# A change to a kernel

A Trainium2 kernel in Tile. Each change is traced through the code before it is run; then its result is given, and at the end why.

## The inputs

From the reference program:

~~~python
D_MODEL = 1024
BATCH = 1
SEQ = 1024
DEPTH = 2
DEC_BATCH = 8
DEC_SEQ = 8
PAST_LEN = 1024
PAGE_SIZE = 128
N_META = 16
N_EVEN = (DEPTH + 1) // 2
N_ODD = DEPTH // 2
D_SSM = D_MODEL // 2
SSM_GROUP = 16
N_SSM_GROUPS = D_SSM // SSM_GROUP
SSM_STATE = 64
HEAD_DIM = 64
N_Q_HEADS = (D_MODEL // 2) // HEAD_DIM
N_KV_HEADS = 2
GQ = N_Q_HEADS // N_KV_HEADS
D_Q = N_Q_HEADS * HEAD_DIM
D_KV = N_KV_HEADS * HEAD_DIM
D_IN_MIX = D_SSM + D_Q + 2 * D_KV
D_OUT_MIX = D_SSM + D_Q
WINDOW = 128
BLOCK = 128
N_BUCKETS = 32
MAX_DISTANCE = 128
CONV_DIM = D_MODEL
CONV_WIDTH = 31
D_FF = 2816
FFN_CONV_WIDTH = 3
EPS = 1e-6
NEG_INF = -1e30
kernel_name = 'hybrid_s5_swa_conformer_decode_step'
_first_inputs = setup_inputs
_narrow_inputs = setup_inputs
~~~

The reference program's inputs, by name, type and shape:

~~~text
x_prompt: float32 [1, 1024, 1024]
x_sample: float32 [8, 8, 1024]
state_ssm_re: float32 [1, 8, 32, 64]
state_ssm_im: float32 [1, 8, 32, 64]
cache_swa_k: float32 [1, 8, 128, 2, 64]
cache_swa_v: float32 [1, 8, 128, 2, 64]
state_conv: float32 [1, 8, 30, 1024]
state_ffn: float32 [2, 8, 2, 2816]
meta_tokens: float32 [16, 1024]
g_mix: float32 [2, 1024]
g_ffn: float32 [2, 1024]
g_final: float32 [1024]
w_in_mix: float32 [1, 1024, 1280]
ssm_lambda_re: float32 [1, 32, 64]
ssm_lambda_im: float32 [1, 32, 64]
ssm_log_step: float32 [1, 32]
ssm_b_re: float32 [1, 32, 64, 16]
ssm_b_im: float32 [1, 32, 64, 16]
ssm_c_re: float32 [1, 32, 16, 64]
ssm_c_im: float32 [1, 32, 16, 64]
ssm_d: float32 [1, 512]
ssm_w_glu: float32 [1, 512, 512]
ssm_b_glu: float32 [1, 512]
rel_bias: float32 [32, 8]
attn_sinks: float32 [1, 8]
w_out_mix: float32 [1, 1024, 1024]
conv_w_pw1: float32 [1, 1024, 2048]
conv_w_dw: float32 [1, 31, 1024]
conv_b_dw: float32 [1, 1024]
conv_ln_g: float32 [1, 1024]
conv_ln_b: float32 [1, 1024]
conv_w_pw2: float32 [1, 1024, 1024]
ffn_w_up: float32 [2, 1024, 5632]
ffn_w_conv: float32 [2, 3, 2816]
ffn_b_conv: float32 [2, 2816]
ffn_w_down: float32 [2, 2816, 1024]
~~~

## The kernel

This version passes the check below. Parts that the changes do not touch are left out, as marked.

~~~python
import math
from contextlib import ExitStack
import numpy as np
import concourse.bass as bass
import concourse.tile as tile
from concourse import mybir
from concourse._compat import with_exitstack
from concourse.masks import make_identity
F32 = mybir.dt.float32
F32R = mybir.dt.float32r
AF = mybir.ActivationFunctionType
OP = mybir.AluOpType
# ... lines 13 to 15 left out
P = 128
D = 1024
KT = D // P
# ... lines 19 to 30 left out
NK = 138
NKP = 130
GROUPS = (6, 6, 5, 5)
NRAW = 4
NSPL = 5
# ... lines 36 to 44 stand in the diff
        self.n = n
        self.c = n // 2
        self.np = np_
        self.col0 = col0
        self.toks = [0, 128, 256, 384, n - 128]
class Weights:
    def __init__(self, nk, dma):
        self.nk = nk
        self.dma = dma
        n = -(-nk // 4)
        size = -(-nk // n)
        self.cuts = [(i * size, min(size, nk - i * size)) for i in range(n)]
# ... lines 57 to 62 left out
class Pair:
    def __init__(self, a, b):
        self.units = [a, b]
class Unit:
    def __init__(self, w, act, s, epi):
        self.w = w
        self.act = act
        self.s = s
        self.epi = epi
def dap(t, off, dims):
    return bass.AP(tensor=t.tensor, offset=t.offset + off, ap=dims)
class Trunk:
    def __init__(self, ctx, tc, a, o, stop=None, dbg=None):
        self.ctx, self.tc, self.nc = ctx, tc, tc.nc
        self.a, self.o = a, o
        self.A = Stream("A", 528, 528, 0)
# ... lines 79 to 84 stand in the diff
        tc, ctx = self.tc, self.ctx
        mk = lambda name, bufs=1, **k: ctx.enter_context(
            tc.tile_pool(name=name, bufs=bufs, reuse_waits="tile", **k))
        self.dram = ctx.enter_context(tc.tile_pool(name="dram", bufs=1, space=DRAM))
        self.psu = ctx.enter_context(tc.tile_pool(name="psu", bufs=3, space=PSUM))
        self.psb = ctx.enter_context(tc.tile_pool(name="psb", bufs=2, space=PSUM))
# ... lines 91 to 94 left out
        self.wraw = mk("wraw", NRAW)
# ... lines 96 to 98 left out
        f = lambda name, shape: self.dram.tile(shape, F32, name=name, tag=name)
        self.uD = f("uD", [512, 8 * NK])
        self.mD = f("mD", [P, 32 * P])
# ... lines 102 to 104 left out
        self.yD = f("yD", [512, 8 * NK])
# ... lines 106 to 108 left out
        self.bD = f("bD", [8, P, 384])
    def right(self, name, bufs=1):
        return self.tc.alloc_tile_pool(name=name, bufs=bufs, side="right", reuse_waits="tile")
    def t_tile(self, cols=600, name="tt"):
        while self.later and self.nt - min(x[1] for x in self.later) > NT - 3:
            self.tick()
        self.nt += 1
        return self.tr.tile([P, 600], F32, tag="t", name=name)[:, :cols]
    def small(self, shape, name="sm"):
        return self.tiny.tile(shape, F32, tag="s", name=name, padded_shape=[P, 16])
    def bank(self, name="bk"):
        return self.psb.tile([P, 512], F32, tag="b", name=name)
    def xtile(self, s, k):
        return (self.xA if s is self.A else self.xB)[:, k, :]
    def actpair(self, kind, k, n, rows=P):
        hi = self.act.tile([P, 576], F32R, tag=f"{kind}{k}h", name=f"{kind}{k}h")
        lo = self.act.tile([P, 576], F32R, tag=f"{kind}{k}l", name=f"{kind}{k}l")
        return hi[:, :n], lo[:, :n]
    def chain(self, *stages, mark=None):
        mark = self.nt if mark is None else mark
# ... lines 129 to 153 left out
    def wblock(self, w2d, r0, nk, c0):
        def dma(raw, k0, n):
            r = r0 + k0 * P
            self.nc.sync.dma_start(raw[:, :n, :], w2d[r:r + n * P, c0:c0 + P].rearrange("(k p) m -> p k m", p=P))
        return Weights(nk, dma)
# ... lines 159 to 166 left out
    def wblock_oattn(self, m):
        w = self.a["w_out_mix"][0]
        def dma(raw, k0, n):
            for h in range(2):
                r0 = 512 + h * 256
                self.nc.sync.dma_start(raw[h * HD:(h + 1) * HD, :4, :],
                                       w[r0:r0 + 256, m * P:(m + 1) * P].rearrange("(k p) m -> p k m", p=HD))
        return Weights(4, dma)
# ... lines 175 to 187 left out
            raw = self.wraw.tile([P, 4, P], F32, tag="raw", name="raw")
# ... lines 189 to 212 left out
    def mm(self, units):
# ... lines 214 to 222 left out
        nk = units[0].w.nk
# ... lines 224 to 241 left out
    def pump(self):
        self.tick()
        for ent in list(self.bg):
            ent[2] += 0.5 * ent[1]
            while ent[2] >= 1:
                ent[2] -= 1
                try:
                    next(ent[0])
                except StopIteration:
                    self.bg.remove(ent)
                    break
    def add_bg(self, gen, rate=1.0):
        self.bg.append([gen, rate, 0.0])
# ... lines 255 to 272 left out
        ps = self.psu.tile([P, 2, 512], F32, tag="u", name="psum_s")
# ... lines 274 to 280 left out
        ps = self.psu.tile([P, 2, 512], F32, tag="u", name="psum_r")
# ... lines 282 to 299 left out
    def sq_acc(self, s, m, st):
        nc = self.nc
        if m == 0:
            st["acc"] = self.tr.tile([P, 576], F32, tag=f"acc{s.name}", name="acc", bufs=1)[:, :s.n]
# ... lines 304 to 308 left out
    def norm(self, s, gcol, kind, st, wait=4):
        for _ in range(wait):
# ... lines 311 to 313 left out
        for _ in range(5):
# ... lines 315 to 320 left out
    def start_norm(self, s, gname, g0, kind, st):
        st["h"] = []
        self.add_bg(self.norm(s, self.pc[gname] + g0, kind, st), 2)
    def epi_res(self, s, m, st=None):
        def epi(ps):
            nc = self.nc
            x = self.xtile(s, m)
            nc.vector.tensor_tensor(x.rearrange("p (a b) -> p a b", a=2), ps[:, :, :s.c],
                                    x.rearrange("p (a b) -> p a b", a=2), op=OP.add)
            if st is not None:
                self.chain(lambda: None, lambda: self.sq_acc(s, m, st))
        return epi
    def constants(self):
# ... lines 334 to 337 left out
        self.pt = c.tile([P, 512], F32, name="pt", tag="pt")
# ... lines 339 to 346 left out
    def load_x(self, s):
        nc, a = self.nc, self.a
        xp, xs, meta = a["x_prompt"][0], a["x_sample"].rearrange("b t d -> (b t) d"), a["meta_tokens"]
        kind = "a" if s is self.A else "y"
# ... lines 351 to 366 left out
    def take_x(self, s, wait):
# ... lines 368 to 373 left out
        rows = self.xrow
        ssq = self.const.tile([P, 2, 5], F32, name="ssq" + s.name, tag="ssq" + s.name)
        for t, off in enumerate(s.toks):
            lo = 512 if t == 4 else off
            hi = min(off + P, s.n)
            for hf in range(2):
                v = rows[2 * t + hf]
                junk = self.t_tile(512, "junk")
                nc.scalar.activation(junk, v, AF.Square, accum_out=ssq[:, hf, t:t + 1])
                ps = self.bank("xps") if s is self.B else self.psu.tile([P, 2, 512], F32, tag="u", name="xps")[:, hf]
# ... lines 384 to 392 left out
        for _ in range(wait):
# ... lines 394 to 397 left out
        out = self.h0A if s is self.A else self.h0B
        for k in range(KT):
            self.make_h(s, R, self.pc["g_mix"], "a" if s is self.A else "y", k, out)
            yield
    def load_params(self):
        nc, a = self.nc, self.a
        rows = [("g_mix", 16), ("g_ffn", 16), ("g_final", 8), ("ssm_b_glu", 4), ("ssm_d", 4),
                ("ffn_b_conv", 44), ("conv_b_dw", 8), ("conv_ln_g", 8), ("conv_ln_b", 8),
                ("ffn_w_conv", 132), ("conv_w_dw", 248)]
        self.pc = {}
# ... lines 408 to 410 left out
        for name, n in rows:
            self.pc[name] = r
            done = 0
            while done < n:
                take = min(n - done, P - r % P)
                nc.gpsimd.dma_start(self.pst[r % P:r % P + take, r // P, :],
                                    dap(a[name], done * P, [[P, take], [1, P]]))
# ... lines 418 to 433 stand in the diff
        if s is self.A:
            return self.xa.tile([P, KT, 552], F32, name="xA", tag="xA")
        return self.xb.tile([P, KT, 576], F32, name="xB", tag="xB")
    def spill(self, s):
        t, d = (self.xA, self.xaD) if s is self.A else (self.xB, self.xbD)
        self.nc.sync.dma_start(d.rearrange("p (k n) -> p k n", k=KT), t)
    def reload(self, s):
        t = self.area(s)[:, :, :s.n]
        d = self.xaD if s is self.A else self.xbD
        for h in range(2):
            self.nc.sync.dma_start(t[:, 4 * h:4 * h + 4], d.rearrange("p (k n) -> p k n", k=KT)[:, 4 * h:4 * h + 4])
        if s is self.A:
            self.xA = t
        else:
            self.xB = t
# ... lines 449 to 475 left out
    def prep_loads(self):
        nc, a, pp = self.nc, self.a, self.prep
        self.bt = pp.tile([P, 2, 16, 16], F32, name="bt", tag="bt")
        self.prow = pp.tile([P, 2, 4, 9, 16], F32, name="rows", tag="ee").rearrange("p a b c d -> p (a b c d)")[:16]
        rows = self.prow[:, :3 * P + 2]
# ... lines 481 to 497 left out
    def s5_prep1(self):
# ... lines 499 to 501 left out
        rows = self.prow
        V.tensor_copy(rows[:, 2 * P:3 * P].rearrange("p (g q) -> p g q", g=2),
                      rows[:, 3 * P:3 * P + 2].unsqueeze(2).to_broadcast([16, 2, 64]))
        ps = self.bank("psp")
# ... lines 506 to 510 left out
        lr, li, ls, dt, th, t1, t2, nn, dec, cs, sn, cre, cim, ar, ai, den = (pl[:, i, :] for i in range(16))
# ... lines 512 to 541 left out
        V.tensor_tensor(t1, ar, lr, op=OP.mult)
        V.tensor_tensor(t2, ai, li, op=OP.mult)
        V.tensor_tensor(t1, t1, t2, op=OP.add)
        V.tensor_tensor(cre, t1, den, op=OP.mult)
        yield
        V.tensor_tensor(t1, ai, lr, op=OP.mult)
        V.tensor_tensor(t2, ar, li, op=OP.mult)
        V.tensor_tensor(t1, t1, t2, op=OP.subtract)
        V.tensor_tensor(cim, t1, den, op=OP.mult)
        yield
    def s5_rot(self):
# ... lines 553 to 578 left out
        for _ in range(3):
# ... lines 580 to 598 left out
        for j in range(4):
            g4 = slice(4 * j, 4 * j + 4)
            tt = pp.tile([P, 2, 4, 9, 16], F32, name="tj", tag="tj")
            t1 = tz[:, 0:576].rearrange("p (g q b) -> p g q b", g=4, q=9)
# ... lines 603 to 611 left out
    def s5_prep(self):
# ... lines 613 to 658 left out
        ps = self.bank("psh")
# ... lines 660 to 664 left out
        for j in range(4):
# ... lines 666 to 683 left out
            y1 = self.t_tile(512, "y1").rearrange("p (g s c) -> p g s c", g=4, s=8)
            y2 = self.t_tile(512, "y2").rearrange("p (g s c) -> p g s c", g=4, s=8)
# ... lines 686 to 699 left out
            z = self.t_tile(240, "kz")
            V.memset(z[:, 0:112], 0.0)
            nc.scalar.copy(z[:, 112:240], ps[:, 0:P])
            dcol = self.pc["ssm_d"] + j
            V.scalar_tensor_tensor(z[:, 112:128], mask16, self.pt[:, dcol:dcol + 1], z[:, 112:128],
                                   op0=OP.mult, op1=OP.add)
            for s in range(8):
                nc.sync.dma_start(dap(self.mD, s * 16 * 4096 + 8 * j * P, [[P, 8], [4096, 16], [1, P]]),
                                  z[:, 112 - 16 * s:240 - 16 * s])
            yield
            for ri in range(2):
# ... lines 711 to 714 left out
                xf = self.t_tile(512, "xf")
                nc.scalar.copy(xf, ps)
                nc.sync.dma_start(dap(self.xfD, ri * 16 * P + 4 * j * P, [[32 * P, P], [1, 512]]), xf)
                yield
    def s5_main(self, gA):
# ... lines 720 to 750 stand in the diff
            for ri, ps in ((0, pr), (1, pi)):
                for gl in range(2):
                    for g2 in range(2):
                        nc.tensor.matmul(ps[g2 * 64:(g2 + 1) * 64, gl * NK:(gl + 1) * NK],
                                         xf[:, ri, gl, g2 * 64:(g2 + 1) * 64], u[:, 2 * gl + g2, :],
                                         start=True, stop=True)
            vr = pr[:, :2 * NK].rearrange("p (g k) -> p g k", g=2)
            vi = pi[:, :2 * NK].rearrange("p (g k) -> p g k", g=2)
            co, si = T[:, 0, :, 1:NKP + 1], T[:, 1, :, 1:NKP + 1]
            t1 = self.t_tile(2 * NKP, "t1").rearrange("p (g k) -> p g k", g=2)
            t2 = self.t_tile(2 * NKP, "t2").rearrange("p (g k) -> p g k", g=2)
            V.tensor_tensor(X[:, 0], vr[:, :, :NKP], co, op=OP.mult)
            V.tensor_tensor(t2, vr[:, :, :NKP], si, op=OP.mult)
            V.tensor_tensor(X[:, 1], vi[:, :, :NKP], co, op=OP.mult)
            V.tensor_tensor(t1, vi[:, :, :NKP], si, op=OP.mult)
            nc.scalar.copy(self.xs[:, 0, 2 * i:2 * i + 2, :], vr[:, :, NKP:NK])
            nc.scalar.copy(self.xs[:, 1, 2 * i:2 * i + 2, :], vi[:, :, NKP:NK])
            V.tensor_tensor(X[:, 1], X[:, 1], t2, op=OP.subtract)
            V.tensor_tensor(X[:, 0], X[:, 0], t1, op=OP.add)
        def stage2(i):
            T, X, H = t_(i), x_(i), h_(i)
            g0 = 2 * i
            for ri in range(2):
                for gl in range(2):
                    V.tensor_tensor_scan(X[:, ri, gl], self.r8[:, g0 + gl:g0 + gl + 1].to_broadcast([P, NKP]),
                                         X[:, ri, gl], 0.0, op0=OP.mult, op1=OP.add)
            t1 = self.t_tile(2 * NKP, "d1").rearrange("p (g k) -> p g k", g=2)
            t2 = self.t_tile(2 * NKP, "d2").rearrange("p (g k) -> p g k", g=2)
            co, si = T[:, 0, :, 1:NKP + 1], T[:, 1, :, 1:NKP + 1]
            hr, hi = H[:, 0, :, 1:NKP + 1], H[:, 1, :, 1:NKP + 1]
            V.memset(H[:, :, :, 0:1], 0.0)
            V.tensor_tensor(hr, co, X[:, 0], op=OP.mult)
            V.tensor_tensor(t2, si, X[:, 0], op=OP.mult)
            V.tensor_tensor(hi, co, X[:, 1], op=OP.mult)
            V.tensor_tensor(t1, si, X[:, 1], op=OP.mult)
            V.tensor_tensor(hi, hi, t2, op=OP.add)
            V.tensor_tensor(hr, hr, t1, op=OP.subtract)
            V.tensor_copy(self.hf[:, :, g0:g0 + 2], H[:, :, :, NKP])
            for ri in range(2):
                V.tensor_copy(H[:, ri, :, NKP:NK], self.h0[:, ri, :, g0:g0 + 2].rearrange("p b g -> p g b"))
        def stage3(i, g2, ys):
            u, m1, E, H = u_(i), m_(i), e_(i), h_(i)
# ... lines 793 to 810 left out
        for _ in range(4):
# ... lines 812 to 815 left out
        for i in range(10):
# ... lines 817 to 820 left out
            if i < 8:
                stage1(i)
                load(i + 2, xf_, self.xfD, P)
                yield
            if i >= 2:
                ys = self.t_tile(4 * NK, "ys").rearrange("p (g k) -> p g k", g=4)
# ... lines 827 to 829 left out
            if i >= 2:
                load_u(i + 2)
                load_m(i)
                load(i, e_, self.eD, P)
# ... lines 834 to 837 left out
            if i in (4, 6, 8):
                while self.nq < 4:
                    yield
                yr = self.s5_read(self.A, i // 2 - 2, "a", 0)
            if i in (5, 7, 9):
                self.s5_gelu(self.A, yr, i // 2 - 2, "a", 0, gA)
                yield
        yr = self.s5_read(self.A, 3, "a", 0)
        hs = self.t_tile(256, "hs").rearrange("p (r b g) -> p r b g", r=2, b=8)
        w = self.t_tile(256, "hw").rearrange("p (r b g) -> p r b g", r=2, b=8)
# ... lines 848 to 854 left out
        for _ in range(3):
            yield
        self.s5_gelu(self.A, yr, 3, "a", 0, gA)
        yield
        ps = self.bank("sps")
# ... lines 860 to 862 left out
        so = self.t_tile(512, "so")
        nc.scalar.copy(so[:, :256], ps[:, :256])
        nc.scalar.copy(so[:16, 256:512], ps[:16, 256:512])
# ... lines 866 to 872 stand in the diff
        y = y.rearrange("p (t k) -> p t k", t=8)
        self.nc.sync.dma_start(y, dap(self.yD, j * P * 8 * NK + s.col0 // 8, [[8 * NK, P], [NK, 8], [1, kk]]))
        return y
    def s5_gelu(self, s, y, j, kind, k0, out):
        nc = self.nc
        gt = self.t_tile(s.n, "gt")
        nc.scalar.activation(gt.rearrange("p (k t) -> p k t", t=8), y.rearrange("p t k -> p k t"),
                             AF.Gelu_apprx_tanh)
        hi, lo = self.actpair(kind, k0 + j, s.n)
# ... lines 882 to 906 stand in the diff
                             start=True, stop=True)
# ... lines 908 to 920 stand in the diff
            t = self.t_tile(s.n, "qst")
            self.nc.scalar.copy(t.rearrange("p (a b) -> p a b", a=2), ps[:, :, :s.c])
            self.nc.sync.dma_start(self.qD[j, :, s.col0:s.col0 + s.n], t)
# ... lines 924 to 928 left out
    def epi_v(self, s):
        def epi(ps):
            t = self.t_tile(s.n, "vst")
            self.chain(lambda: self.nc.scalar.copy(t.rearrange("p (a b) -> p a b", a=2), ps[:, :, :s.c]),
                       lambda: None, lambda: self.v_rows(s, t))
# ... lines 934 to 940 stand in the diff
            nc.tensor.transpose(ps[:, b * P:(b + 1) * P], vt[:, off + b * P:off + (b + 1) * P], self.ident)
        vtok = ap.tile([P, 4, P], F32, name="v" + s.name, tag="v" + s.name)
        nc.scalar.copy(vtok.rearrange("p a b -> p (a b)"), ps)
        if s is self.A:
# ... lines 945 to 953 left out
    def softmax_rows(self, pt, nq, nh, nk, sink, nsink):
        nc = self.nc
        V = nc.vector
        mx = self.small([P, 4], "mx")[:nq, :nh]
        V.tensor_reduce(mx, pt, axis=AX.X, op=OP.max)
        nm = self.small([P, 4], "nm")[:nq, :nh]
        V.scalar_tensor_tensor(nm, mx, -1.0, nsink[:nq], op0=OP.mult, op1=OP.min)
        es = self.small([P, 4], "es")[:nq, :nh]
        V.tensor_tensor(es, sink[:nq], nm, op=OP.add)
        sm = self.small([P, 4], "smx")[:nq, :nh]
        for h in range(nh):
            nc.scalar.activation(pt[:, h, :], pt[:, h, :], AF.Exp, bias=nm[:, h:h + 1], accum_out=sm[:, h:h + 1])
        nc.scalar.activation(es, es, AF.Exp)
        return sm, es
    def softmax_fin(self, pt, nh, sm, es):
        V = self.nc.vector
        V.tensor_tensor(sm, sm, es, op=OP.add)
        V.reciprocal(sm, sm)
        for h in range(nh):
# ... lines 973 to 986 stand in the diff
        for _ in range(4):
            yield
        n = len(todo)
        for i in range(n + 2):
            if i >= 2:
                (c0, nq, kc0, nk, bcol, vsegs, oc), kv = todo[i - 2]
                d = live[i - 2]
                d["PT"] = []
                for k, (vt, ko, m) in enumerate(vsegs):
                    ps = self.bank("tps")
# ... lines 997 to 1003 stand in the diff
            if 0 <= i - 1 < n:
                d = live[i - 1]
                self.softmax_fin(d["P"], 4, *d["s"])
                yield
            if i < n:
# ... lines 1009 to 1015 stand in the diff
                    for hh in range(2):
                        nc.tensor.matmul(v[:, hh, :], q[hs, 2 * pr + hh, :], self.kT[hs, kc0:kc0 + nk],
                                         start=True, stop=True)
                    h0 = 4 * kv + 2 * pr
                    V.scalar_tensor_tensor(pt[:, 2 * pr:2 * pr + 2, :], v, HD ** -0.5,
                                           self.bias[:nq, h0:h0 + 2, bcol:bcol + nk], op0=OP.mult, op1=OP.add)
                    if pr == 0:
                        yield
                sl = slice(4 * kv, 4 * kv + 4)
                sm, es = self.softmax_rows(pt, nq, 4, nk, self.sink[:, sl], self.nsink[:, sl])
                live[i] = {"P": pt, "s": (sm, es)}
                if kv == 0:
                    load_q(i // 2 + 1)
                yield
            if i >= 2:
                (c0, nq, kc0, nk, bcol, vsegs, oc), kv = todo[i - 2]
                hs = slice(64 * kv, 64 * kv + 64)
                d = live.pop(i - 2)
                ps = self.bank("ops")
                v = ps.rearrange("p (h k) -> p h k", h=4)[hs, :, :nq]
                for k, (vt, ko, m) in enumerate(vsegs):
                    nc.tensor.matmul(v, vt[:m, hs], d["PT"][k], start=(k == 0), stop=(k == len(vsegs) - 1))
# ... lines 1038 to 1045 stand in the diff
        for b in range(1, 4):
            c0 = 16 + b * P
            tasks.append((c0, P, c0 - P, 256, 0, [(vA[:, b - 1], 0, P), (vA[:, b], P, P)], c0))
        yield from self.attn_blocks(tasks, at)
        yield from self.split_at(self.A, st, "a", 4)
    def split_at(self, s, st, kind, k0):
        for j in range(4):
            hi, lo = self.actpair(kind, k0 + j, s.n)
            self.split(st["at"][:, j, :s.n], hi, lo, then=lambda p=(hi, lo): st["atp"].append(p))
            yield
# ... lines 1056 to 1061 stand in the diff
        vA, vB, vt = self.vA, self.vB, self.vsT
        nc.sync.dma_start(dap(self.o["swa_v_p"], 0, [[P, P], [1, P]]), vB[:, 3])
        tasks = []
# ... lines 1065 to 1068 left out
        yield from self.attn_blocks(tasks, at)
        ps = self.bank("kps")
# ... lines 1071 to 1073 left out
        so = self.t_tile(384, "so")
        nc.scalar.copy(so[:, :P], ps[:, :P])
        nc.scalar.copy(so[:64, P:384], ps[:64, P:384])
        nc.sync.dma_start(dap(self.o["swa_k_p"], 0, [[P, P], [1, P]]), so[:, :P])
        for nm, cch, c0 in (("swa_k_s", "cache_swa_k", P), ("swa_v_s", "cache_swa_v", 2 * P)):
# ... lines 1079 to 1085 stand in the diff
            kc = SB[:, 2 * grp, :512].rearrange("p (b d) -> p b d", b=4)
            vc = SB[:, 2 * grp + 1, :512].rearrange("p (b d) -> p b d", b=4)
            nc.sync.dma_start(kc, dap(a["cache_swa_k"], grp * 4 * P * P, [[P, P], [P * P, 4], [1, P]]))
            nc.sync.dma_start(vc, dap(a["cache_swa_v"], grp * 4 * P * P, [[P, P], [P * P, 4], [1, P]]))
# ... lines 1090 to 1097 left out
        for grp in range(2):
            kc = kcs[grp]
            kt = SB[:, 4 + grp, :544].rearrange("p (b k) -> p b k", b=4)
            vn = SB[:8, 6 + grp, :512].rearrange("p (b d) -> p b d", b=4)
# ... lines 1102 to 1113 left out
            kts.append(kt)
            vns.append(vn)
            yield
# ... lines 1117 to 1123 stand in the diff
                ps = self.bank("sps")
                for b in range(4):
                    bb = 4 * grp + b
                    nc.tensor.matmul(ps[32 * b:32 * b + 32, :136], qs[hs, bb, :], kt[hs, b, :],
                                     start=True, stop=True)
                nc.vector.scalar_tensor_tensor(pt[:, kv, :], ps[:, :136], HD ** -0.5, self.bias_s[:, kv, :],
                                               op0=OP.mult, op1=OP.add)
            sums.append(self.softmax_rows(pt, P, 2, 136, self.sink_s, self.nsink_s))
            pts.append(pt)
# ... lines 1133 to 1136 left out
        for grp in range(2):
            pt = pts[grp]
            ps = self.bank("tps")
# ... lines 1140 to 1146 stand in the diff
            yield
        for grp in range(2):
            t, vc, vn = trs[grp], vcs[grp], vns[grp]
            ps = self.bank("ops")
            for kv in range(2):
                hs = slice(64 * kv, 64 * kv + 64)
                for b in range(4):
                    out = ps[hs, 32 * b:32 * b + 32]
                    nc.tensor.matmul(out, vc[:, b, hs], t[:, kv, 32 * b:32 * b + 32], start=True, stop=False)
                    nc.tensor.matmul(out, vn[:, b, hs], t[:8, 2 + kv, 32 * b:32 * b + 32], start=False, stop=True)
            nc.scalar.copy(at[:, :, 512 + 32 * grp:544 + 32 * grp].rearrange("p j (b t) -> p j b t", b=4),
                           ps[:, :P].rearrange("p (b j t) -> p j b t", b=4, j=4))
            yield
    def epi_u(self, s, j):
        def epi(ps):
# ... lines 1162 to 1164 left out
            us = self.t_tile(s.n, "us").rearrange("p (s k) -> p s k", s=8)
            dst = us.rearrange("p s (a k) -> p a k s", a=2)
# ... lines 1167 to 1169 left out
            nc.sync.dma_start(dap(self.uD, j * P * 8 * NK + s.col0 // 8, [[8 * NK, P], [NK, 8], [1, kk]]), us)
        return epi
    def epi_glu(self, s, m, g, kind, k0, out):
        def epi(ps):
            nc = self.nc
            th = self.t_tile(s.n, "th")
            nc.scalar.activation(th.rearrange("p (a b) -> p a b", a=2), ps[:, :, :s.c], AF.Tanh,
                                 bias=self.hbglu[:, m:m + 1], scale=0.5)
            t = self.t_tile(s.n, "ya")
            hi, lo = g[m]
            nc.vector.tensor_tensor(t, hi.bitcast(F32), lo.bitcast(F32), op=OP.add)
            nc.vector.scalar_tensor_tensor(t, th, 1.0, t, op0=OP.add, op1=OP.mult)
            ohi, olo = self.actpair(kind, k0 + m, s.n)
            self.split(t, ohi, olo, scale=0.5, then=lambda: out.append((ohi, olo)))
        return epi
    def ffn(self, layer, s, h, st):
# ... lines 1186 to 1253 left out
    def load_fstate(self, layer):
        nc, a = self.nc, self.a
        st = self.fst
# ... lines 1257 to 1260 left out
        for _ in range(8):
            yield
        ps = self.bank("fps")
# ... lines 1264 to 1270 left out
        for _ in range(3):
            yield
        ps = self.bank("fps")
# ... lines 1274 to 1283 left out
    def pw1(self, s, h, st):
        w = self.a["conv_w_pw1"][0]
        items = []
# ... lines 1287 to 1316 left out
    def conv_prepare(self, s):
# ... lines 1318 to 1330 left out
        for _ in range(8):
            yield
        for b in range(DB):
            st = sts[b // 4][:120, (b % 4) * 256:(b % 4 + 1) * 256]
# ... lines 1335 to 1345 left out
        for _ in range(8):
# ... lines 1347 to 1363 left out
    def conv_bg(self, s, st, per=1):
# ... lines 1365 to 1367 left out
        area = self.area(s)
# ... lines 1369 to 1393 left out
        for _ in range(3):
# ... lines 1395 to 1412 left out
        for _ in range(4):
# ... lines 1414 to 1416 left out
        for _ in range(5):
# ... lines 1418 to 1444 left out
    def final_out(self, s, st, fast=False):
        nc = self.nc
        gc = self.pc["g_final"]
        self.flush()
        r = self.tok_sums(s, st["acc"])
        for k in range(KT):
            x = self.xtile(s, k)
            nc.vector.tensor_scalar(x, x, self.pt[:, gc + k:gc + k + 1], None, op0=OP.mult)
            if not fast and k % 4 == 3:
                yield
        for t, off in enumerate(s.toks):
            ot = self.cpool.tile([P, D], F32, tag="ot", name="ot", bufs=2)
# ... lines 1457 to 1467 left out
            if s is self.A:
                r0, dst = {0: (16, yp[0:112]), 4: (112, yp[496:512])}.get(t, (0, yp[off - 16:off + 112]))
            else:
                r0, dst = (64, ysm) if t == 4 else (0, yp[512 + off:640 + off])
            nc.sync.dma_start(dst, ot[r0:r0 + dst.shape[0]])
            if not fast:
                yield
    def build(self):
        nc, a, tc = self.nc, self.a, self.tc
        A, B = self.A, self.B
        self.pools()
        self.ctx.enter_context(tc.manual_schedule())
        items = []
        add = items.append
        bg = lambda g, r: (lambda: self.add_bg(g(), r))
        self.h0A, self.h0B = [], []
        win = a["w_in_mix"][0]
        w2 = a["conv_w_pw2"][0]
        wg = a["ssm_w_glu"][0]
        wo = a["w_out_mix"][0]
# ... lines 1488 to 1505 stand in the diff
            self.attn = tc.alloc_tile_pool(name="attn", bufs=1, reuse_waits="tile")
            self.kT = self.attn.tile([P, 1104], F32, name="kT", tag="kT")
# ... lines 1508 to 1511 left out
            self.load_to(NRAW)
            self.prep_loads2()
# ... lines 1514 to 1529 stand in the diff
            ks = [Unit(self.wblock(win, 0, KT, 1024), h, s, self.epi_k(s)),
                  Unit(self.wblock(win, 0, KT, 1152), h, s, self.epi_v(s))]
# ... lines 1532 to 1539 stand in the diff
                    yield
                yr = self.s5_read(B, j, "y", 4)
                for _ in range(4):
                    yield
                self.s5_gelu(B, yr, j, "y", 4, gB)
# ... lines 1545 to 1571 stand in the diff
        ups, tail = self.ffn(0, A, (lambda: nstA["h"]), pA)
        items += ups
        add(self.drain_bg)
        items += tail[:2]
        def after_attn():
            for _ in self.split_at(B, atB, "a", 0):
                self.tick()
            self.reload(B)
            self.attn2.release()
            self.attn.release()
            self.cpool = self.right("cpool")
# ... lines 1583 to 1585 left out
            self.add_bg(self.load_fstate(0), 1)
        add(after_attn)
        items += tail[2:]
        obs = [Unit(self.wblock_oattn(m), (lambda: atB["atp"]), B, self.epi_res(B, m, pB)) for m in range(KT)]
        add(lambda: self.start_norm(A, "g_mix", KT, "y", pA))
        items += obs
        cA, cB = {}, {}
        def start_conv(s, st, rate):
            self.spill(s)
            st["zp"] = []
            self.add_bg(self.conv_bg(s, st), rate)
        add(lambda: [None for _ in self.conv_prepare(A)])
        pw = self.pw1(A, (lambda: pA["h"]), cA)
        add(lambda: self.start_norm(B, "g_ffn", 0, "a", pB))
        items += pw[:2] + [lambda: start_conv(A, cA, RA)] + pw[2:]
        qA, qB = {}, {}
        ups, tail = self.ffn(0, B, (lambda: pB["h"]), qB)
        items += ups
        items += [lambda: cA.update(go=1)] + tail[:2] + [lambda: self.add_bg(self.store_fstate(0), 1)] + tail[2:]
        p2 = [Unit(self.wblock(w2, 0, KT, m * P), (lambda: cA["zp"]), A, self.epi_res(A, m, qA)) for m in range(KT)]
        add(lambda: self.start_norm(B, "g_mix", KT, "y", qB))
        add(lambda: self.add_bg(self.conv_prepare(B), 1))
        items += p2
        pw = self.pw1(B, (lambda: qB["h"]), cB)
        add(lambda: self.start_norm(A, "g_ffn", KT, "a", qA))
        items += pw[:2] + [lambda: start_conv(B, cB, RB)] + pw[2:]
        add(lambda: self.add_bg(self.store_cstate(), 1))
        rA, rB = {}, {}
        ups, tail = self.ffn(1, A, (lambda: qA["h"]), rA)
        items += ups
        items += [lambda: cB.update(go=1)] + tail[:4]
# ... lines 1617 to 1629 left out
        for _ in self.final_out(B, zB, fast=True):
# ... lines 1631 to 1665 left out
    for name, shape in _OUTS:
# ... lines 1667 to 1671 left out
~~~

## The check

Each version is built for the chip and then run in the instruction-level simulator with its race detector on. The run must end, and the outputs must be finite and agree with the reference within bounds. A version can fail by a data race, a semaphore race, a deadlock, NaN or inf, wrong values, a read of memory that it has not written, or a refusal by the build. The simulator fills memory that was never written with NaN and refuses most reads of bytes that still belong to an earlier tile. Tile gives a tile its slot at its first write; tiles of one tag take their slots in the order in which the code first writes them, while other ready work may be reordered; a deadlock over slots is found when the kernel is built.

## Change 1, to the kernel above

~~~diff
--- before.py
+++ after.py
@@ -36,9 +36,9 @@
 NT = 5
 NB = 2
 R5 = 1.0
-RT = 1.5
+RT = 1.0
 RA = 1.0
-RB = 1.0
+RB = 0.9
 class Stream:
     def __init__(self, name, n, np_, col0):
         self.name = name
@@ -79,6 +79,7 @@
         self.B = Stream("B", 576, 512, 528)
         self.bg = []
         self.later = []
+        self.nbuf = {}
         self.now = self.nt = 0
         self.dbg = dbg or {}
     def pools(self):
@@ -418,16 +419,15 @@
                 done += take
                 r += take
         self.npar = r
-    def take_params(self, t0, t1):
-        nc = self.nc
-        r, pc = self.npar, self.pc
+    def take_params(self, rows=None):
+        nc = self.nc
+        r, pc = rows or self.npar, self.pc
         ps = self.bank("pps")
-        for t in range(t0, t1):
+        for t in range(-(-r // P)):
             n = min(P, r - t * P)
             nc.tensor.transpose(ps[:, t * P:t * P + n], self.pst[:n, t, :], self.ident[:n, :n])
-        r = min(r, t1 * P)
-        nc.vector.tensor_copy(self.pt[:, t0 * P:r], ps[:, t0 * P:r])
-        if t0 == 0:
+        nc.vector.tensor_copy(self.pt[:, :r], ps[:, :r])
+        if not rows:
             for t, n, w in ((self.hbglu, "ssm_b_glu", 4), (self.hlng, "conv_ln_g", 8), (self.hlnb, "conv_ln_b", 8)):
                 nc.vector.tensor_scalar(t, self.pt[:, pc[n]:pc[n] + w], 0.5, None, op0=OP.mult)
     def area(self, s):
@@ -720,31 +720,28 @@
         nc = self.nc
         V = nc.vector
         sp = self.s5p
-        SA = self.area(self.A)
-        SB = self.area(self.B)
+        wp = self.s5w
         self.xs = sp.tile([P, 2, 16, 8], F32, name="xs", tag="xs")
         self.hf = sp.tile([P, 2, 16], F32, name="hf", tag="hfin")
-        us = lambda i: SA[:, 7, :4 * NK] if i % 4 == 3 else SB[:, i % 4, :4 * NK]
-        u_ = lambda i: us(i).rearrange("p (g k) -> p g k", g=4)
-        xf_ = lambda i: SB[:, 3 + i % 2, :512].rearrange("p (r g q) -> p r g q", r=2, g=2)
-        t_ = lambda i: SB[:, 5 + i % 2, :528].rearrange("p (r g n) -> p r g n", r=2, g=2)
-        e_ = lambda i: (SB[:, 7] if i % 2 else SA[:, 0])[:, :512].rearrange("p (r g q) -> p r g q", r=2, g=2)
-        m_ = lambda i: SA[:, 1 + i % 2, :512].rearrange("p (g q) -> p g q", g=4)
-        x_ = lambda i: SA[:, 3 + i % 2, :4 * NKP].rearrange("p (r g k) -> p r g k", r=2, g=2)
-        h_ = lambda i: SA[:, 5 + i % 2, :4 * NK].rearrange("p (r g k) -> p r g k", r=2, g=2)
+        def slot(tag, shape, n):
+            ts = [wp.tile([P] + shape, F32, name=tag, tag=f"{tag}{q}") for q in range(n)]
+            return lambda i: ts[i % n]
+        u_, m_ = slot("u", [4, NK], 4), slot("m", [4, P], 2)
+        xf_, t_, e_ = slot("xf", [2, 2, P], 2), slot("T", [2, 2, 132], 2), slot("e", [2, 2, P], 2)
+        x_, h_ = slot("X", [2, 2, NKP], 2), slot("H", [2, 2, NK], 2)
         half = lambda d, i, n: dap(d, 2 * i * n, [[32 * n, P], [16 * n, 2], [1, 2 * n]])
         flat3 = lambda v: v.rearrange("p r g n -> p r (g n)")
         def load_u(i):
             if i < 8:
                 for g in range(4):
-                    nc.sync.dma_start(us(i)[:, g * NK:(g + 1) * NK],
+                    nc.sync.dma_start(u_(i)[:, g, :],
                                       dap(self.uD, (4 * i + g) * 16 * 8 * NK, [[NK, 8], [8 * NK, 16], [1, NK]]))
         def load(i, v, d, n):
             if i < 8:
                 nc.sync.dma_start(flat3(v(i)), half(d, i, n))
         def load_m(i):
             if i < 8:
-                nc.sync.dma_start(SA[:, 1 + i % 2, :512], dap(self.mD, 4 * i * P, [[4096, P], [1, 512]]))
+                nc.sync.dma_start(m_(i).rearrange("p g q -> p (g q)"), dap(self.mD, 4 * i * P, [[4096, P], [1, 512]]))
         def stage1(i):
             u, xf, T, X = u_(i), xf_(i), t_(i), x_(i)
             pr, pi = self.bank("xr"), self.bank("xi")
@@ -866,7 +863,6 @@
         for ri, (ps_, pp_) in enumerate((("ssm_re_s", "ssm_re_p"), ("ssm_im_s", "ssm_im_p"))):
             nc.sync.dma_start(dap(self.o[ps_], 0, [[P, P], [1, P]]), so[:, ri * P:(ri + 1) * P])
             nc.sync.dma_start(dap(self.o[pp_], 0, [[P, 16], [1, P]]), so[:16, 256 + ri * P:256 + (ri + 1) * P])
-        self.s5done = 1
     def s5_read(self, s, j, kind, k0):
         kk = s.n // 8
         y = self.act.tile([P, 576], F32, tag=f"{kind}{k0 + j}h", name="yrd")[:, :s.n]
@@ -882,25 +878,18 @@
         self.split(gt, hi, lo, then=lambda: out.append((hi, lo)))
     def attn_setup(self):
         nc, a = self.nc, self.a
-        ap = self.attn2
-        self.bias = ap.tile([P, 8, 256], F32, name="bias", tag="bias")
-        self.bias_s = ap.tile([P, 2, 136], F32, name="bias_s", tag="bias_s")
+        ap = self.attn
+        SA = self.area(self.A).rearrange("p a b -> p (a b)")
         self.sink = ap.tile([P, 8], F32, name="sink", tag="sink")
         self.nsink = ap.tile([P, 8], F32, name="nsink", tag="nsink")
-        self.sink_s = ap.tile([P, 2], F32, name="sink_s", tag="sink_s")
-        self.nsink_s = ap.tile([P, 2], F32, name="nsink_s", tag="nsink_s")
-        rel = self.t_tile(392, "rel")
+        rel = SA[:, 0:392]
         nc.vector.memset(rel[32:33, 0:8], NEG)
         nc.sync.dma_start(rel[0:32, 0:8], a["rel_bias"])
         nc.sync.dma_start(rel[0:33, 8:392], a["c_onehot"])
         nc.sync.dma_start(self.sink, dap(a["attn_sinks"], 0, [[0, P], [1, 8]]))
-        for b in range(4):
-            for kv in range(2):
-                nc.sync.dma_start(self.sink_s[32 * b:32 * b + 32, kv:kv + 1],
-                                  dap(a["attn_sinks"], 4 * kv, [[1, 4], [0, 8], [1, 1]]))
-        yield
+        for _ in range(4):
+            yield
         nc.vector.tensor_scalar(self.nsink, self.sink, -1.0, None, op0=OP.mult)
-        nc.vector.tensor_scalar(self.nsink_s, self.sink_s, -1.0, None, op0=OP.mult)
         for h in range(8):
             ps = self.bank("bps")
             nc.tensor.matmul(ps[:, :384], rel[0:33, h:h + 1].to_broadcast([33, P]), rel[0:33, 8:392],
@@ -908,13 +897,39 @@
             sb = self.t_tile(384, "bsb")
             nc.scalar.copy(sb, ps[:, :384])
             nc.sync.dma_start(self.bD[h], sb)
-            if h % 2:
-                yield
-        nc.sync.dma_start(self.bias, dap(self.bD, 127, [[383, P], [P * 384, 8], [1, 256]]))
+            yield
+        while len(self.h0B) < KT:
+            yield
+        SB = self.area(self.B).rearrange("p a b -> p (a b)")
+        self.load_bias(SB[:, 0:2048].rearrange("p (h k) -> p h k", h=8))
+        self.atA = SB[:, 2048:2048 + 4 * 528].rearrange("p (j n) -> p j n", j=4)
+        v4 = lambda c, k: SA[:, c:c + 4 * k].rearrange("p (h k) -> p h k", h=4)
+        self.abuf = {"P": [v4(0, 256), v4(1024, 256)], "PT": [v4(2048, P), v4(2560, P)],
+                     "q": [v4(3072, P), v4(3584, P)]}
+        for _ in range(4):
+            yield
+    def load_bias(self, t):
+        self.bias = t
+        self.nc.sync.dma_start(t, dap(self.bD, 127, [[383, P], [P * 384, 8], [1, 256]]))
+    def attn_setup_s(self):
+        nc, a = self.nc, self.a
+        ap = self.attn2
+        self.load_bias(ap.tile([P, 8, 256], F32, name="bias", tag="bias"))
+        self.bias_s = ap.tile([P, 2, 136], F32, name="bias_s", tag="bias_s")
+        self.sink_s = ap.tile([P, 2], F32, name="sink_s", tag="sink_s")
+        self.nsink_s = ap.tile([P, 2], F32, name="nsink_s", tag="nsink_s")
         for b in range(4):
             for kv in range(2):
-                nc.sync.dma_start(self.bias_s[32 * b:32 * b + 32, kv, :],
-                                  dap(self.bD, 4 * kv * P * 384 + 127, [[P * 384, 4], [383, 8], [1, 136]]))
+                nc.gpsimd.dma_start(self.sink_s[32 * b:32 * b + 32, kv:kv + 1],
+                                    dap(a["attn_sinks"], 4 * kv, [[1, 4], [0, 8], [1, 1]]))
+                nc.gpsimd.dma_start(self.bias_s[32 * b:32 * b + 32, kv, :],
+                                    dap(self.bD, 4 * kv * P * 384 + 127, [[P * 384, 4], [383, 8], [1, 136]]))
+        nc.gpsimd.tensor_scalar(self.nsink_s, self.sink_s, -1.0, None, op0=OP.mult)
+        self.abuf = {k: [ap.tile([P, 4, n], F32, name=k, tag=f"{k}{i}") for i in range(2)]
+                     for k, n in (("P", 256), ("PT", P), ("q", P))}
+    def buf(self, kind):
+        self.nbuf[kind] = self.nbuf.get(kind, 0) + 1
+        return self.abuf[kind][self.nbuf[kind] % 2]
     def epi_q(self, s, j):
         def epi(ps):
             self.nq += 1
@@ -934,7 +949,7 @@
         return epi
     def v_rows(self, s, vt):
         nc = self.nc
-        ap = self.attn if s is self.A else self.attn2
+        ap = self.attn
         off = 16 if s is self.A else 0
         ps = self.bank("vps")
         for b in range(4):
@@ -973,14 +988,13 @@
             V.tensor_scalar(pt[:, h, :], pt[:, h, :], sm[:, h:h + 1], None, op0=OP.mult)
     def attn_blocks(self, tasks, at):
         nc = self.nc
-        ap = self.attn2
         V = nc.vector
         todo = [(t, kv) for t in tasks for kv in range(2)]
         qs, live = {}, {}
         def load_q(i):
             if i < len(tasks):
                 c0, nq = tasks[i][:2]
-                q = ap.tile([P, 4, P], F32, name="qb", tag="qb", bufs=2)[:, :, :nq]
+                q = self.buf("q")[:, :, :nq]
                 nc.sync.dma_start(q, dap(self.qD, c0, [[1104, P], [P * 1104, 4], [1, nq]]))
                 qs[i] = q
         load_q(0)
@@ -997,7 +1011,7 @@
                     v = ps.rearrange("p (h k) -> p h k", h=4)[:m, :, :nq]
                     for h in range(4):
                         nc.tensor.transpose(v[:, h, :], d["P"][:, h, ko:ko + m], self.ident[:nq, :nq])
-                    t = ap.tile([P, 4, P], F32, name="PT", tag="PT", bufs=2)[:m, :, :nq]
+                    t = self.buf("PT")[:m, :, :nq]
                     nc.scalar.copy(t, v)
                     d["PT"].append(t)
                     yield
@@ -1009,7 +1023,7 @@
                 (c0, nq, kc0, nk, bcol, vsegs, oc), kv = todo[i]
                 hs = slice(64 * kv, 64 * kv + 64)
                 q = qs[i // 2]
-                pt = ap.tile([P, 4, 256], F32, name="P", tag="P", bufs=2)[:nq, :, :nk]
+                pt = self.buf("P")[:nq, :, :nk]
                 for pr in range(2):
                     ps = self.bank("sps")
                     v = ps.rearrange("p (h k) -> p h k", h=2)[:nq, :, :nk]
@@ -1038,8 +1052,7 @@
                 nc.scalar.copy(at[hs, :, oc:oc + nq], v)
                 yield
     def attn_A(self, st):
-        at = self.attn2.tile([P, 4, 576], F32, name="at", tag="at")
-        st["at"] = at
+        at = st["at"] = self.atA
         vm, vA = self.vm, self.vA
         tasks = [(0, 16, 0, 16, 128, [(vm, 0, 16)], 0),
                  (16, P, 0, 144, 112, [(vm, 0, 16), (vA[:, 0], 16, P)], 16)]
@@ -1056,6 +1069,7 @@
     def attn_B(self, st):
         nc, a = self.nc, self.a
         ap = self.attn2
+        self.attn_setup_s()
         SB = self.area(self.B)
         at = self.attn2.tile([P, 4, 576], F32, name="at", tag="at")
         st["at"] = at
@@ -1079,7 +1093,7 @@
             nc.sync.dma_start(dap(self.o[nm], 120 * P, [[P * P, 8], [P, 8], [1, P]]), so[:64, c0:c0 + P])
             nc.sync.dma_start(dap(self.o[nm], 0, [[P * P, 8], [1, 120 * P]]),
                               dap(a[cch], 8 * P, [[P * P, 8], [1, 120 * P]]))
-        q = ap.tile([P, 4, P], F32, name="qb", tag="qb", bufs=2)[:, :, :64]
+        q = self.buf("q")[:, :, :64]
         nc.sync.dma_start(q, dap(self.qD, 1040, [[1104, P], [P * 1104, 4], [1, 64]]))
         kcs, vcs = [], []
         for grp in range(2):
@@ -1117,7 +1131,7 @@
         pts, sums, trs = [], [], []
         for grp in range(2):
             kt = kts[grp]
-            pt = ap.tile([P, 4, 256], F32, name="P", tag="P", bufs=2).rearrange("p a b -> p (a b)")[:, :272]
+            pt = self.buf("P").rearrange("p a b -> p (a b)")[:, :272]
             pt = pt.rearrange("p (v k) -> p v k", v=2)
             for kv in range(2):
                 hs = slice(64 * kv, 64 * kv + 64)
@@ -1140,7 +1154,7 @@
             for kv in range(2):
                 nc.tensor.transpose(ps[:, kv * P:(kv + 1) * P], pt[:, kv, 0:P], self.ident)
                 nc.tensor.transpose(ps[:8, 256 + kv * P:256 + (kv + 1) * P], pt[:, kv, P:136], self.ident)
-            t = ap.tile([P, 4, P], F32, name="PT", tag="PT", bufs=2)
+            t = self.buf("PT")
             nc.scalar.copy(t[:, 0:2].rearrange("p a b -> p (a b)"), ps[:, :256])
             nc.scalar.copy(t[:8, 2:4].rearrange("p a b -> p (a b)"), ps[:8, 256:512])
             trs.append(t)
@@ -1488,18 +1502,22 @@
         atA, atB = {"atp": []}, {"atp": []}
         gA, gB, yaA, yaB = [], [], [], []
         self.nu = self.nq = self.s5done = 0
-        def mixers():
+        def s5():
             yield from self.s5_prep()
             while self.nu < 8:
                 yield
             self.prep.release()
-            self.attn2 = tc.alloc_tile_pool(name="attn2", bufs=1, reuse_waits="tile")
-            self.add_bg(self.s5_main(gA), R5)
+            self.s5w = self.right("s5w")
+            yield from self.s5_main(gA)
+            self.s5w.release()
+            self.s5p.release()
+            self.s5done = 1
+            yield
+        def attn():
             yield from self.attn_setup()
             while self.nq < 4:
                 yield
-            self.add_bg(self.attn_A(atA), RT)
-            yield
+            yield from self.attn_A(atA)
         def start():
             self.s5p = self.right("s5p")
             self.prep = self.right("prep")
@@ -1514,16 +1532,17 @@
             p1 = self.s5_prep1()
             for i, _ in enumerate(self.take_x(A, 1)):
                 if i == 4:
-                    self.take_params(0, 1)
+                    self.take_params(16)
                 next(p1, None)
                 self.tick()
-            self.take_params(1, 4)
+            self.take_params()
             for _ in p1:
                 pass
             self.s5_rot()
             self.load_x(B)
             self.add_bg(self.take_x(B, 4), 2)
-            self.add_bg(mixers(), 1.5)
+            self.add_bg(attn(), RT)
+            self.add_bg(s5(), R5)
         add(start)
         def in_units(s, h):
             us = [Unit(self.wblock(win, 0, KT, j * P), h, s, self.epi_u(s, j)) for j in range(4)]
@@ -1532,8 +1551,7 @@
             return us, ks + [Unit(self.wblock_q(j), h, s, self.epi_q(s, j)) for j in range(4)]
         uA, kA = in_units(A, lambda: self.h0A)
         uB, kB = in_units(B, lambda: self.h0B)
-        items += [Pair(uA[0], uA[1])] + uA[2:] + kA[:2] + uB + kA[2:]
-        items += kB
+        items += [Pair(kA[0], kA[1])] + kA[2:] + uA + uB + kB
         def gelu_b():
             for j in range(4):
                 while self.ydone <= j:
@@ -1545,27 +1563,25 @@
                 yield
         add(bg(gelu_b, 1))
         nstA, nstB = {}, {}
-        for m in range(4):
-            add(Unit(self.wblock(wg, 0, 4, m * P), gA, A, self.epi_glu(A, m, gA, "y", 0, yaA)))
-        def free_s5():
+        gluA = [Unit(self.wblock(wg, 0, 4, m * P), gA, A, self.epi_glu(A, m, gA, "y", 0, yaA)) for m in range(4)]
+        gluB = [Unit(self.wblock(wg, 0, 4, m * P), gB, B, self.epi_glu(B, m, gB, "y", 0, yaB)) for m in range(4)]
+        yaAu = [Unit(self.wblock(wo, 0, 4, m * P), yaA, A, self.epi_res(A, m, nstA)) for m in range(KT)]
+        yaBu = [Unit(self.wblock(wo, 0, 4, m * P), yaB, B, self.epi_res(B, m)) for m in range(KT)]
+        oA = [Unit(self.wblock_oattn(m), (lambda: atA["atp"]), A, self.epi_res(A, m)) for m in range(KT)]
+        def back():
+            while len(atA["atp"]) < 4:
+                self.pump()
+            self.reload(A)
+            self.reload(B)
+        add(back)
+        items += oA[:6] + gluA + oA[6:] + yaAu
+        add(lambda: self.start_norm(A, "g_ffn", 0, "a", nstA))
+        items += gluB + yaBu
+        def start_attn_b():
             while not self.s5done:
                 self.pump()
-            self.s5p.release()
-            self.reload(A)
-            self.reload(B)
-        add(free_s5)
-        for m in range(KT):
-            add(Unit(self.wblock(wo, 0, 4, m * P), yaA, A, self.epi_res(A, m)))
-        for m in range(4):
-            add(Unit(self.wblock(wg, 0, 4, m * P), gB, B, self.epi_glu(B, m, gB, "y", 0, yaB)))
-        yaBu = [Unit(self.wblock(wo, 0, 4, m * P), yaB, B, self.epi_res(B, m)) for m in range(KT)]
-        items += yaBu[:NB]
-        for m in range(KT):
-            add(Unit(self.wblock_oattn(m), (lambda: atA["atp"]), A, self.epi_res(A, m, nstA)))
-        add(lambda: self.start_norm(A, "g_ffn", 0, "a", nstA))
-        items += yaBu[NB:]
-        def start_attn_b():
             self.spill(B)
+            self.attn2 = tc.alloc_tile_pool(name="attn2", bufs=1, reuse_waits="tile")
             self.add_bg(self.attn_B(atB), 0.7)
         add(start_attn_b)
         pA, pB = {}, {}
~~~

### Trace

1. The hunks, in order.
 - Rates `RT`, `RB`, and a dict `nbuf`.
 - `take_params(rows)`: pst, pt, one bank.
 - `s5_main`: the u/m/xf/T/e/X/H buffers move from areas A and B to a new right-side pool `s5w`. `s5done` moves.
 - `attn_setup`: `rel` goes into area A; bias and `atA` into area B; P/PT/q buffers into area A. sink and nsink move to pool `attn`.
 - New `load_bias`, `attn_setup_s` (gpsimd DMAs, one gpsimd op) and `buf`.
 - `v_rows` always uses `attn`. `attn_blocks` and `attn_B` use `buf`, and `attn_A` takes `self.atA`.
 - `mixers` is split into `s5()` and `attn()`; unit order changes; `back` replaces `free_s5`; `attn2` opens in `start_attn_b`.

2. take_params. The row counts sum to 16+16+8+4+4+44+8+8+8+132+248 = 496. `take_params(16)` has `range(1)`, n=16: one transpose into `ps[:, 0:16]`, then a copy of pt columns 0..15. `g_mix` is the first row set of 16, which is what `make_h` needs. The later `take_params()` does t=0..3 with n=128,128,128,112, writes 496 of 512 columns and copies exactly 496. The halved biases are made only there, from columns just written. Columns 0..15 are rewritten with the same values, ordered by tracked accesses. Whether the start row `r` is zero is left out, but that line is unchanged.

3. s5w shapes. Bytes per partition: u 4×2208=8832, m 2×2048=4096, xf 4096, T 2×2112=4224, e 4096, X 2×2080=4160, H 2×2208=4416; total 33920. `half(d,i,132)` gives [P,2,264] and `flat3` of [P,2,2,132] gives the same. T is read up to column NKP+1=131, inside 132. H is written at 0, 1..130 and 130..137, inside 138. The u buffers rotate over 4 and the rest over 2, the same counts as the old lambdas `i % 4` and `i % 2`. A slot overwritten at i+2 is the same logical slot as before, so the same reads precede it, and the tracker orders them inside the tile.

4. Space. Before, `attn2` coexisted with `s5p` and held bias 8192, at 9216, P 8192, PT 4096, qb 4096, vB 2048, bias_s 1088 and small ones: 36928 at least. Now `s5w` (33920) plus vB 2048 in `attn` is 35968, slightly less. During prep, `attn` grows by about 2 KiB of vB plus small tiles. That total cannot be formed, as pool and prep sizes are left out. The Trainium skill's SBUF page gives about 208 KiB usable; some doubt stays.

5. Pool stack. Right: s5p, prep; `prep.release()`, then s5w, then `s5w.release()`, `s5p.release()`. Left: attn, then attn2 in `start_attn_b`, released attn2 first and attn second. Both are last-in first-out. `cpool` opens on the right in `after_attn`, and `start_attn_b` waits `while not self.s5done` first, so s5p is gone.

6. Area A bounds. The flat size is 8×552=4416. P views are 0..1023 and 1024..2047; PT 2048..3071; q 3072..4095. `rel` is 0..391 and overlaps the first P view; its last readers are the eight `bps` matmuls, issued before any P write, in the same tile and hence ordered. Area B flat is 4608: bias 0..2047, atA 2048..4159. Output columns reach 16+3·128+128=528, the width of atA.

7. Is area A free when `rel` is written? Pool xa has one live tile, so old xA must have no later reader. `take_x(A)` is exhausted in `start` before `attn()` is added, and its last statements are the `make_h` calls. A deferred stage of `make_h` could still read xA; its body is left out. After the last `make_h` come one tick in `start` and two in the pumps before the first attn step (rate 1.0 adds 0.5 per pump). A read of x in a very late stage would be needed for trouble. Area B is guarded outright by `while len(self.h0B) < KT`. Whether `s5_prep` borrows an area (`tz` is defined in left-out lines) cannot be told.

8. Spills. `reload(A)` and `reload(B)` need xaD and xbD written earlier. No spill in `start` is among the changes, and old `s5_main` overwrote both areas, which `free_s5` then reloaded; the spill must precede the final `make_h` loop of `take_x`, since nothing follows that loop. B is therefore spilled before h0B is full, and area B is taken only after that.

9. `buf` rotation in `attn_blocks`. Trip i=0: P0 written. i=1: P0 normalised, P1 written. i=2: P0 transposed to PT, P1 normalised, then P2 goes over P0 after the transposes. i=11: only the last transposes and products. PT takes at most two per trip (two `vsegs`), read by the trip's last matmuls before the next trip writes. q of task t is loaded at i=2(t-1), over task t-2, last read at i=2t-3. In `attn_B`, the two group trips of P and PT take alternate buffers, whatever the parity of `nbuf`. All hold.

10. Order of units against act tags. h0A lives in a0..a7. `attn_A` may start once nq=4, with the four uA units still reading h0A, and its end writes a4..a7. Could that come before uA ends? attn needs h0B, then about 4+10×6 yields at half a step per pump, over 120 pumps, against four units of 8 k-steps. The pumps per k-step are left out; even three give 96. `s5_main` writes a0..a3 only after `nu` reaches 8, so uA is finished. `gelu_b` (y4..y7) is added after kB, and gluA (y0..y3) comes later still.

11. Data before reading. `epi_q` issues its qD store in the epilogue that raises `nq`, so `load_q(0)` follows four stores. vm and vA come from the first Pair, four units earlier, so `v_rows` has run. kT of A is also in the Pair.

12. `back` pumps until atp has 4, so P, PT, q, bias and atA have no readers when both areas are reloaded. Then oA[:6] adds to x; gluA needs gA, filled by the still-running s5. yaAu carries nstA for m=0..7 and then the norm starts, after every A contribution is added. yaB overwrites y0..y3 only after yaAu. Every residual is added once.

13. attn_setup_s. bias_s reads up to 127+7·383+135 within a head's 49152 elements. The gpsimd DMA is legal here. The Trainium skill's DMA page leaves order to the completion semaphore, and the generated waits supply it between the DMAs and `nc.gpsimd.tensor_scalar`. Its operands are in SBUF, so the skill's PSUM ban on GpSimd does not apply. All of sink_s is written: 4 row groups × 2 columns. bD is already complete.

14. Slots under the new overlap. `attn_setup` now runs beside `s5_prep`: each head holds one t tile and one bank with no yield before their last use. `stage1` takes two banks without yielding. The long-held `rel` leaves the t pool, which eases it.

15. Weighing. No printed line gives a failure. The riskiest new access is the `rel` write into area A; what closes it is that `take_x(A)` runs out before `attn()` is added, except for unseen deferred stages. A slot cycle there comes first among the remaining risks, then space in the prep phase. The forecast is a pass.

Verdict before the run: it passes the check (chance of passing: 75 in 100).

### Result

The version passed the check.

## Why change 1 passed

A near version deadlocked:

~~~text
DeadlockException: Deadlock detected!
Tile raw_4071 (needed by I-4072, InstDMACopy from kernel.py::158) is waiting for a slot of tag 'raw' (without tag= or offset=, a tile's tag is its name) of pool 'wraw' (bufs=4); all of that tag's slots are held by raw_3911, raw_3951, raw_3991, raw_4031.
Tile y0h_4039 (needed by I-4041, InstActivation from kernel.py::146) is waiting for a slot of tag 'y0h' (without tag= or offset=, a tile's tag is its name) of pool 'act' (bufs=1); all of that tag's slots are held by y0h_3879.
[cut]
~~~

From that version to this one:

~~~diff
--- before.py
+++ after.py
@@ -1575,7 +1575,7 @@
             self.reload(B)
         add(back)
-        items += oA + gluA + gluB + yaAu
+        items += oA[:6] + gluA + oA[6:] + yaAu
         add(lambda: self.start_norm(A, "g_ffn", 0, "a", nstA))
-        items += yaBu
+        items += gluB + yaBu
         def start_attn_b():
             while not self.s5done:
~~~

The easiest break is the single slot of tag `y0h` in pool `act`. `gluA` and `gluB` both write their outputs with `epi_glu(..., "y", 0, ...)`, so both take `y0h` to `y3h`, and A's copies stay live until `yaAu` has read `yaA`.

The near version issued `oA + gluA + gluB + yaAu`. Its message shows `y0h_4039`, needed by an activation, waiting for `y0h_3879`. The ids are 160 apart, four steps of the 40 seen between the `raw` tiles. That makes them likely the first outputs of `gluB` and `gluA`.

`raw_4071` waits on four held `raw` tiles, and all five are likely weight blocks of `yaAu`, whose units come after `gluB`. The readers that would free `y0h_3879` therefore stand behind the write that needs its slot. The blocked activation likely also stops the work that would free the `raw` slots.

The passing order has `yaAu` before `items += gluB + yaBu`, so every reader of A's gated tiles is issued first. The rule comes from the message: one slot, held until released. No run separates this from the accompanying `oA[:6]` move, but only the `gluB` move touches that tag order. The deadlock was found at build, so nothing reached a chip.

The trace in hindsight. Step 12 decided it: "yaB overwrites y0..y3 only after yaAu" is exactly the order that the near version lost, though it got one clause and no slot count. Step 15 put the main risk at the `rel` write instead; the near run puts it at `y0h`.

One false step. Step 3: "T is read up to column NKP+1=131"; the slice `1:NKP + 1` ends at column 130.

Step 7 rested on left-out deferred stages, step 8 on an inferred spill, step 10 on an unprinted number of pumps, and step 11 on left-out lines of `epi_k` and `v_rows`; the `qD` store itself is printed right after `self.nq += 1`. The pass settles these for the simulator, and the build settles the space doubt of step 4 and the slot doubt of step 15. None is settled for a chip.

To carry over. When units are reordered under a manual schedule, list for each single-slot activation tag the units that write it and the units that read it, and check that every reader of the old tile is issued before the next writer.
